# A change to a kernel

A Trainium2 kernel in Tile for eight cores. Each change is traced through the code before it is run; then its result is given, and at the end why.

## The inputs

From the reference program:

~~~python
D_MODEL = 1024
BATCH = 1
SEQ = 512
DEPTH = 1
FOX_HEADS = 8
FOX_HEAD_DIM = D_MODEL // 16
GLA_HEADS = 4
GLA_HEAD_K = D_MODEL // 16
GLA_HEAD_V = D_MODEL // 8
GLA_GATE_RANK = 16
GLA_GATE_TAU = 16.0
GLA_CHUNK = 64
Q_BLOCK = 128
FOX_W = FOX_HEADS * FOX_HEAD_DIM
GLA_KW = GLA_HEADS * GLA_HEAD_K
GLA_VW = GLA_HEADS * GLA_HEAD_V
D_MIX = FOX_W + GLA_VW
IN_SPLITS = (FOX_W, FOX_W, FOX_W, FOX_HEADS, GLA_KW, GLA_KW, GLA_VW, GLA_VW, GLA_GATE_RANK)
D_IN = FOX_W * 3 + FOX_HEADS + GLA_KW * 2 + GLA_VW * 2 + GLA_GATE_RANK
N_MEM = 256
MEM_HEADS = 4
MEM_HEAD_DIM = D_MODEL // MEM_HEADS
D_FF = 2816
MACARON_W = 0.5
RMS_EPS = 1e-6
kernel_name = "fox_gla_hymba_macaron_sandwich_layer"
_drawn_inputs = setup_float32
def setup_float32(seed: int = 0) -> dict:
    key = jax.random.key(0)
    ks = jax.random.split(key, 24)
    L = DEPTH
    return {
        "x": jax.random.normal(ks[0], (BATCH, SEQ, D_MODEL), jnp.float32),
        "mem": jax.random.normal(ks[1], (BATCH, N_MEM, D_MODEL), jnp.float32),
        "ffn1_g_pre": _gain(ks[2], (L, D_MODEL)),
        "ffn1_w_gu": _normal(ks[3], (L, D_MODEL, 2 * D_FF), D_MODEL ** -0.5),
        "ffn1_w_down": _normal(ks[4], (L, D_FF, D_MODEL), D_FF ** -0.5),
        "ffn1_g_post": _gain(ks[5], (L, D_MODEL)),
        "mix_g_pre": _gain(ks[6], (L, D_MODEL)),
        "mix_w_in": _normal(ks[7], (L, D_MODEL, D_IN), D_MODEL ** -0.5),
        "mix_w_a2": _normal(ks[8], (L, GLA_GATE_RANK, GLA_KW), GLA_GATE_RANK ** -0.5),
        "mix_b_a": _normal(ks[9], (L, GLA_KW), 0.1),
        "mix_b_f": _normal(ks[10], (L, FOX_HEADS), 0.1),
        "mix_g_gla": _gain(ks[11], (L, GLA_VW)),
        "mix_w_out": _normal(ks[12], (L, D_MIX, D_MODEL), D_MIX ** -0.5),
        "mix_g_post": _gain(ks[13], (L, D_MODEL)),
        "mem_g_pre": _gain(ks[14], (L, D_MODEL)),
        "mem_g_kv": _gain(ks[15], (L, D_MODEL)),
        "mem_w_q": _normal(ks[16], (L, D_MODEL, D_MODEL), D_MODEL ** -0.5),
        "mem_w_kv": _normal(ks[17], (L, D_MODEL, 2 * D_MODEL), D_MODEL ** -0.5),
        "mem_w_o": _normal(ks[18], (L, D_MODEL, D_MODEL), D_MODEL ** -0.5),
        "mem_g_post": _gain(ks[19], (L, D_MODEL)),
        "ffn2_g_pre": _gain(ks[20], (L, D_MODEL)),
        "ffn2_w_gu": _normal(ks[21], (L, D_MODEL, 2 * D_FF), D_MODEL ** -0.5),
        "ffn2_w_down": _normal(ks[22], (L, D_FF, D_MODEL), D_FF ** -0.5),
        "ffn2_g_post": _gain(ks[23], (L, D_MODEL)),
    }
def setup_float32(seed=0):
    import zlib
    import numpy as np
    out = dict(_drawn_inputs(seed))
    spreads = {}
    factors = {'ffn1_g_pre': 3.118,
     'ffn1_g_post': 4.366,
     'mix_b_a': 2.702,
     'mix_b_f': 4.321,
     'mix_g_gla': 5.984,
     'mix_g_post': 3.968,
     'mem_g_pre': 5.087,
     'mem_g_kv': 3.385,
     'mem_g_post': 17.116,
     'ffn2_g_pre': 31.357,
     'ffn2_g_post': 45.922}
    for name, (base, spread) in spreads.items():
        noise = np.random.default_rng([zlib.crc32(name.encode()), seed]).standard_normal(out[name].shape)
        drawn = base * np.exp(spread * noise) if base else spread * noise
        out[name] = __import__('jax').numpy.asarray(drawn.astype(out[name].dtype))
    for name, factor in factors.items():
        out[name] = (out[name] * factor).astype(out[name].dtype)
    return out
def setup_inputs():
    return {k: jnp.asarray(v).astype(jnp.bfloat16) for k, v in setup_float32(0).items()}
~~~

## The kernel

This version passes the check below. Lines that stand in the diff are not repeated here, as marked.

~~~python
import numpy as np
import ml_dtypes
from concourse import mybir, bass
BF = mybir.dt.bfloat16
F32 = mybir.dt.float32
F16 = mybir.dt.float16
ACT = mybir.ActivationFunctionType
ALU = mybir.AluOpType
EPS = 1e-6
G8 = [list(range(8))]
C4 = ("core_a", "core_b")
C8 = ("core_a", "core_b", "hbm")
def input_shard_spec():
    return {
        "mix_w_a2": (None, None, C4),
        "mix_b_a": (None, C4),
        "mix_b_f": (None, C8),
    }
def consts():
    i = np.arange(128)
# ... lines 21 to 27 stand in the diff
    with (
        tc.sbuf_pool(name="sb", bufs=1) as sb,
        tc.psum_pool(name="ps", bufs=1) as ps,
        tc.manual_schedule(engines={mybir.EngineType.PE, mybir.EngineType.SP, mybir.EngineType.DVE, mybir.EngineType.Activation}),
    ):
        build(tc, nc, ins, outs, sb, ps)
def build(tc, nc, ins, outs, sb, ps):
    V, S, P, T, SP = nc.vector, nc.scalar, nc.gpsimd, nc.tensor, nc.sync
    lo, hi = slice(0, 64), slice(64, 128)
    uid = [0]
    def nm(s):
        uid[0] += 1
        return f"{s}_{uid[0]}"
    def tl(shape, dt, name, tag=None):
        return sb.tile(shape, dt, name=name, tag=tag or name)
    def psb(b, shape=None, dt=F32):
        return ps.tile(shape or [128, 512], dt, name=nm("p"), tag=f"b{b}")
    def after(inst, dep):
        tc.add_manual_dep(inst.ins, dep.ins.name, mybir.DependencyInfo(mybir.DependencyClass.Sync, mybir.DependencyReason.DATA), reason="pace")
    hr = [tl([128, 8, 64], F16, f"hr{t}") for t in range(3)]
    ur = [tl([128, 8, 4, 64], F16, f"ur{j}") for j in range(2)]
    orc = tl([128, 8, 64], F16, "orc")
    kvr = tl([128, 8, 512], F16, "kvr")
    id_np, msk_np, pair_np = consts()
    id_d = nc.inline_tensor(id_np, name="idc")
    msk_d = nc.inline_tensor(msk_np, name="mskc")
    pair_d = nc.inline_tensor(pair_np, name="pairc")
    id16t = tl([128, 128], F16, "id16t")
# ... lines 56 to 63 stand in the diff
    V.memset(warm[:], 0.0)
    def preload(func):
        S.activation(warm[:], warm[:], func)
    zer = tl([128, 512], BF, "zer")
    V.memset(zer[:], 0.0)
    def heat(n, b):
        d = psb(b)
# ... lines 71 to 90 stand in the diff
        for g in range(2):
            for k in range(0, 8, 4):
                SP.dma_start(out=w[:, g, k:k + 4], in_=src[:, g, k:k + 4, bass.ds(pid * 352, 352)])
        return w
    def load_down(name, t):
        src = ins[name][0].rearrange("(R h) n -> h R n", R=8)
        m = 128 if t < 2 else 96
        w = tl([128, 8, 1024], BF, f"{name}{t}", f"dn{t}")
        return w, [
# ... lines 100 to 133 stand in the diff
                S.activation(sq[:], t[:], ACT.Square, accum_out=ssq[:, 0:1])
# ... lines 135 to 165 stand in the diff
        sems=14,
    ) as cc:
        sem = iter(cc.sems)
        def send(dst, src, **kw):
# ... lines 170 to 239 stand in the diff
                    out=uT[:, 4 * j:4 * j + 4, :].rearrange("p (c h) t -> p c h t", h=2),
                    in0=pt[:].rearrange("p (c h) t -> p c h t", h=2),
                    in1=gT[:, g:g + 8].rearrange("p (h c) -> p c h", h=2)[:, 2 * j:2 * j + 2, :].unsqueeze(3).broadcast_to([128, 2, 2, 64]),
                    op=ALU.mult,
                )
                if gather is not None:
                    send(gather[j][:].rearrange("p r k t -> p r (k t)"), uT[:, 4 * j:4 * j + 4, :].rearrange("p k t -> p (k t)"), repeat="R p f -> S p R f")
            return h, uT, last
        KS = [0, 4, 1, 5, 2, 6, 3, 7]
        slot = {k: s for s, k in enumerate(KS)}
# ... lines 250 to 290 stand in the diff
        for k in range(0, 8, 4):
            SP.dma_start(out=wgr[:, k:k + 4, :], in_=win_s[:, k:k + 4, 2568:3080])
        wout = tl([128, 8, 1024], BF, "wout", "wo")
        src = ins["mix_w_out"][0].rearrange("(g R p) n -> g p R n", g=2, p=64)
# ... lines 295 to 317 stand in the diff
            for j, k in enumerate(KS):
                T.matmul(pp[:], lhsT=w[:, k, :], rhs=urv(k), start=(j == 0), stop=(j == 7))
        def v_proj(i):
            for j, k in enumerate(KS):
                for b in range(2):
                    T.matmul(pv[b * 64:(b + 1) * 64, i, :], lhsT=ur[slot[k] // 4][:, 2 * i + b, slot[k] % 4, :], rhs=wv[:, k, :], start=(j == 0), stop=(j == 7))
        v_proj(0)
        v_proj(1)
        sp = tl([128, 512], F32, "sp", "ta")
        cs = tl([128, 512], F32, "cs")
        S.activation(sp[:], pz[:], ACT.Softplus, bias=nbfa[:], scale=-1.0)
        preload(ACT.Exp)
        V.tensor_tensor_scan(out=cs[:], data0=reset[:], data1=sp[:], initial=0.0, op0=ALU.mult, op1=ALU.subtract)
        cbc = tl([128, 512], F32, "cbc")
        V.tensor_copy(cbc[lo, :], cs[lo, :])
        P.tensor_copy(cbc[hi, :], cs[lo, :])
        fq = tl([64, 512], F16, "fq")
        fk = tl([64, 512], F16, "fk")
        S.activation(fk[:], pb[lo, :], ACT.Copy)
        eb = tl([128, 512], F32, "eb", "sg")
        enb = tl([128, 512], F32, "enb", "tb")
        S.activation(enb[hi, :], cs[hi, :], ACT.Exp, scale=-1.0 / 16)
        S.activation(eb[hi, :], cs[hi, :], ACT.Exp, scale=1.0 / 16)
        S.activation(fq[:], pa[lo, :], ACT.Copy, scale=-0.125)
        qd = tl([128, 512], F32, "qd")
        kd = tl([128, 512], F32, "kd")
        qh = tl([128, 512], F16, "qh", "hs0")
        ke = tl([128, 512], F16, "ke", "hs2")
        dsc = tl([128, 64, 8], F32, "dsc")
        vv = tl([128, 4, 128], F16, "vv")
        V.tensor_tensor(out=kd[hi, :], in0=pb[hi, :], in1=enb[hi, :], op=ALU.mult)
        V.scalar_tensor_tensor(out=qd[hi, :], in0=pa[hi, :], scalar=0.125, in1=eb[hi, :], op0=ALU.mult, op1=ALU.mult)
        dec = eb[hi, :].rearrange("p (c t) -> p c t", c=8)[:, :, 63:64]
        P.tensor_tensor(out=ke[hi, :].rearrange("p (c t) -> p c t", c=8), in0=kd[hi, :].rearrange("p (c t) -> p c t", c=8), in1=dec.broadcast_to([64, 8, 64]), op=ALU.mult)
        P.tensor_copy(dsc[hi], eb[hi, :].rearrange("p (c t) -> p t c", c=8)[:, 63:64, :].broadcast_to([64, 64, 8]))
        P.memset(dsc[hi, :, 0:1], 0.0)
        P.tensor_copy(qh[hi, :], qd[hi, :])
        scs = []
        for i in range(4):
            n = (i + 1) * 128
            sc = psb([0, 6, 7, 1][i])
# ... lines 359 to 372 stand in the diff
            ss = tl([128, 512], F32, nm("ss"), f"ss{i % 2}")
            mx = tl([128, 1], F32, nm("mx"), f"mx{i}")
            V.tensor_tensor_reduce(out=ss[:, 0:n], in0=scs[i][:, 0:n], in1=cbc[:, 0:n], scale=1.0, scalar=3e38, op0=ALU.add, op1=ALU.min, accum_out=mx[:])
            pr = tl([128, 512], F16, nm("pr"), ["pr0", "pr1", "pr2", "hs1"][i])
            ls = tl([128, 1], F32, nm("ls"), f"ls{i}")
            S.activation(pr[:, 0:n], ss[:, 0:n], ACT.Exp, bias=mx[:], scale=-1.0, accum_out=ls[:])
            prs.append(pr)
            lss.append(ls)
        def recip(i):
            rl = tl([128, 1], F32, nm("rl"), f"rl_{i}")
            V.reciprocal(rl[:], lss[i][:])
            dg = tl([128, 128], F16, nm("dg"), f"dg{i}")
            V.tensor_scalar(out=dg[:], in0=id16, scalar1=rl[:], scalar2=None, op0=ALU.mult)
            dgs.append(dg)
        pts = [None] * 4
        def turn(i):
            pT = psb([2, 6, 7, 1][i])
            for j in range(i + 1):
                T.matmul(pT[:, j * 128:(j + 1) * 128], lhsT=prs[i][:, j * 128:(j + 1) * 128], rhs=dgs[i][:], start=True, stop=True)
            pts[i] = (pT, tl([128, 512], F16, nm("pTs"), ["pTs0", "pTs1", "junk", "junk2"][i]))
# ... lines 393 to 462 stand in the diff
        grf = grp[hi].rearrange("p r t -> p (r t)")
# ... lines 464 to 478 stand in the diff
        T.matmul(pr_[hi].rearrange("p h t -> p (h t)"), lhsT=ones[lo, :], rhs=dh[:].rearrange("p h t -> p (h t)"), start=True, stop=True)
        V.tensor_tensor(
            out=orc[hi].rearrange("p (h j) t -> p h j t", j=2),
            in0=og[hi].rearrange("p (h j) t -> p h j t", j=2),
            in1=pr_[hi].unsqueeze(2).broadcast_to([64, 4, 2, 64]),
            op=ALU.mult,
# ... lines 485 to 520 stand in the diff
            for m in range(4):
                for j, k in enumerate(KS):
                    T.matmul(pq[:, m, :], lhsT=wq_[k // 4][:, k % 4, (hh * 4 + m) * 128:(hh * 4 + m + 1) * 128], rhs=u2T[:, slot[k], :], start=(j == 0), stop=(j == 7))
            V.tensor_scalar(out=qm[:, hh * 4:hh * 4 + 4], in0=pq[:], scalar1=1.0 / 16, scalar2=None, op0=ALU.mult)
        nmx = tl([128, 2], F32, "mem_nmx")
        pe = tl([128, 2, 256], F16, "mem_p", "pr0")
        lm = tl([128, 2], F32, "mem_l")
        rm = tl([128, 2], F32, "mem_r")
        PT = tl([128, 2, 2, 128], F16, "PT", "pr1")
        om = tl([128, 8, 64], F16, "om", "pTs0")
        pSs = []
        for hh in range(2):
            pS = psb(6 + hh, [128, 256])
            pSs.append(pS)
            for k in range(2):
                for par in range(2):
                    R = (hh * 2 + par) * 2 + k
                    T.matmul(pS[par * 64:(par + 1) * 64, :], lhsT=qm[:, R, :], rhs=kvr[:, R, 0:256], start=(k == 0), stop=(k == 1))
        for hh in range(2):
            V.tensor_reduce(out=nmx[:, hh:hh + 1], in_=pSs[hh][:], axis=mybir.AxisListType.X, op=ALU.max, negate=True)
            S.activation(pe[:, hh, :], pSs[hh][:], ACT.Exp, bias=nmx[:, hh:hh + 1], accum_out=lm[:, hh:hh + 1])
        preload(ACT.Silu)
        pPTs = []
        for hh in range(2):
            V.reciprocal(rm[:, hh:hh + 1], lm[:, hh:hh + 1])
            dg = tl([128, 128], F16, nm("dg"), f"dg{hh}")
            V.tensor_scalar(out=dg[:], in0=id16, scalar1=rm[:, hh:hh + 1], scalar2=None, op0=ALU.mult)
            pPT = psb(hh, [128, 2, 128])
            for i in range(2):
                T.matmul(pPT[:, i, :], lhsT=pe[:, hh, i * 128:(i + 1) * 128], rhs=dg[:], start=True, stop=True)
            (V.tensor_copy if hh == 0 else S.copy)(PT[:, hh], pPT[:])
        for hh in range(2):
            pO = psb(4 + hh, [128, 4, 64])
            for rr in range(4):
                R = hh * 4 + rr
# ... lines 556 to 567 stand in the diff
            if i == 0:
# ... lines 569 to 580 stand in the diff
            V.scalar_tensor_tensor(out=y[:, c * 256:c * 256 + 256], in0=fg[:, c * 256:c * 256 + 256], scalar=r[:], in1=h3[:, c * 256:c * 256 + 256], op0=ALU.mult, op1=ALU.add)
            send(ur[c][:].rearrange("p r k t -> p r (k t)"), y[:, c * 256:c * 256 + 256].bitcast(F16), repeat="R p f -> S p R f")
        for c in range(2):
            for h in range(2):
                (SP if h == 0 else S).dma_start(out=ov[h, c], in_=ur[c][h * 64:(h + 1) * 64].rearrange("p r k t -> p r (k t)").bitcast(BF))
~~~

## The check

Each version is built for the chip and then run in the instruction-level simulator with its race detector on. The run must end, and the outputs must be finite and agree with the reference within bounds. A version can fail by a data race, a semaphore race, a deadlock, NaN or inf, wrong values, a read of memory that it has not written, or a refusal by the build. The simulator fills memory that was never written with NaN and refuses most reads of bytes that still belong to an earlier tile. Tile gives a tile its slot at its first write; tiles of one tag take their slots in the order in which the code first writes them, while other ready work may be reordered; a deadlock over slots is found when the kernel is built.

## Change 1, to the kernel above

~~~diff
--- before.py
+++ after.py
@@ -21,7 +21,7 @@
     cmask = np.where(i[None, :] > i[:, None], 1e30, 0.0).astype(ml_dtypes.bfloat16)
     same = (i[:, None] // 64) == (i[None, :] // 64)
     gmask = np.where(same & (i[:, None] <= i[None, :]), 1.0, 0.0).astype(ml_dtypes.bfloat16)
-    pair = ((i[:, None] % 64) == (i[None, :] % 64)).astype(np.float32)
+    pair = ((i[:, None] % 64) == (i[None, :] % 64)).astype(np.float32) / 1024.0
     return np.eye(128).astype(np.float16), np.concatenate([cmask, gmask], axis=1), pair
 def kernel(tc, ins, outs):
     nc = tc.nc
@@ -56,8 +56,6 @@
     msk = tl([128, 256], BF, "msk")
     pairt = tl([128, 128], F32, "pairt")
     id16, cmask, gmask, pair = id16t[:], msk[:, 0:128], msk[:, 128:256], pairt[:]
-    epst = tl([128, 1], F32, "epst")
-    V.memset(epst[:], EPS)
     mhalf = tl([128, 256], F32, "mhalf")
     V.memset(mhalf[:], -0.5)
     warm = tl([128, 1], F32, "warm")
@@ -71,20 +69,27 @@
         for _ in range(n):
             T.matmul(d[:], lhsT=zer[:, 0:128], rhs=zer[:], start=True, stop=True)
     heat(14, 6)
+    onesr = tl([1, 128], F32, "onesr")
+    P.memset(onesr[:], 1.0)
+    epsr = tl([1, 8], F32, "epsr")
+    P.memset(epsr[:], 0.0)
+    P.memset(epsr[:, 0:1], EPS)
+    P.memset(epsr[:, 3:4], EPS)
+    P.memset(epsr[:, 4:5], EPS / 1024)
+    P.memset(epsr[:, 7:8], EPS)
     preload(ACT.Silu)
     x_d = ins["x"][0]
     xt = [tl([128, 1024], BF, f"xt{i}", ["ss0", "ss1", "ptmp", "ta"][i]) for i in range(4)]
     for i in range(4):
         SP.dma_start(out=xt[i][:], in_=x_d[i * 128:(i + 1) * 128, :])
     pid = SP.partition_id()
+    g1row = tl([8, 128], BF, "g1row")
+    S.dma_start(out=g1row[:], in_=ins["ffn1_g_pre"][0].rearrange("(k p) -> k p", p=128))
     S.dma_start(out=id16t[:], in_=id_d[:])
-    gain_rows = tl([56, 128], BF, "gain_rows")
-    V.memset(gain_rows[32:56, :], 0.0)
-    gnames = ["ffn1_g_pre", "mix_g_pre", "mem_g_pre", "mem_g_kv", "ffn2_g_pre"]
-    for j, n in enumerate(gnames):
-        S.dma_start(out=gain_rows[j * 8:(j + 1) * 8, :], in_=ins[n][0].rearrange("(k p) -> k p", p=128))
-    S.dma_start(out=gain_rows[40:48, 64:128], in_=ins["mix_g_gla"][0].rearrange("(k p) -> k p", p=64))
-    gi = {"ffn1": 0, "mix": 8, "mem": 16, "kv": 24, "ffn2": 32, "gla": 40}
+    gnames = ["mix_g_pre", "mem_g_pre", "mem_g_kv", "ffn2_g_pre"]
+    gi = {"mix": 0, "mem": 8, "kv": 16, "ffn2": 24, "gla": 32}
+    gain_rows = tl([40, 128], BF, "gain_rows")
+    V.memset(gain_rows[32:40, :], 0.0)
     def load_gu(name):
         w = tl([128, 2, 8, 352], BF, name, "gu")
         src = ins[name][0].rearrange("(k p) (g n) -> p g k n", p=128, g=2)
@@ -100,34 +105,62 @@
             (lambda r=r: SP.dma_start(out=w[0:m, r:r + 4, :], in_=src[t * 128:t * 128 + m, r:r + 4, :]))
             for r in (0, 4)
         ]
-    gu1 = load_gu("ffn1_w_gu")
-    dn1, dn1_go = zip(*(load_down("ffn1_w_down", t) for t in range(3)))
-    dn1_go[0][0]()
-    dn1_go[0][1]()
     def load_gain_bc(name, tag):
         g = tl([128, 512], BF, name, tag)
         for h in range(2):
             SP.dma_start(out=g[h * 64:(h + 1) * 64, :], in_=ins[name][0:1, h * 512:(h + 1) * 512].broadcast_to([64, 512]))
         return g
+    gu1 = load_gu("ffn1_w_gu")
+    xown = tl([128, 512], BF, "xown")
+    for h in range(2):
+        SP.dma_start(out=xown[h * 64:(h + 1) * 64, :], in_=x_d[bass.ds(pid * 64, 64), h * 512:(h + 1) * 512])
+    win_s = ins["mix_w_in"][0].rearrange("(k p) n -> p k n", p=128)
+    wa = tl([128, 8, 128], BF, "wa")
+    wb = tl([128, 8, 128], BF, "wb")
+    wv = tl([128, 8, 128], BF, "wv")
+    wz = tl([128, 8, 1], BF, "wz")
+    wga = tl([128, 8, 16], BF, "wga")
+    wd = tl([128, 8, 128], BF, "wd")
+    wa2 = tl([16, 64], BF, "wa2")
+    bfa = tl([128, 1], BF, "bfa")
+    head = pid // 2
+    SP.dma_start(out=wz[:], in_=win_s[:, :, bass.ds(pid + 1536, 1)])
+    SP.dma_start(out=pairt[:], in_=pair_d[:])
+    gp_ffn1 = load_gain_bc("ffn1_g_post", "gpa")
+    for j, n in enumerate(gnames):
+        S.dma_start(out=gain_rows[j * 8:(j + 1) * 8, :], in_=ins[n][0].rearrange("(k p) -> k p", p=128))
+    S.dma_start(out=gain_rows[32:40, 64:128], in_=ins["mix_g_gla"][0].rearrange("(k p) -> k p", p=64))
+    S.dma_start(out=wa2[:], in_=ins["mix_w_a2"][0])
+    S.dma_start(out=bfa[lo, :], in_=ins["mix_b_f"][0:1, 0:1].broadcast_to([64, 1]))
+    S.dma_start(out=bfa[hi, :], in_=ins["mix_b_a"][0].rearrange("(p o) -> p o", o=1))
+    S.dma_start(out=wga[:], in_=win_s[:, :, 3080:3096])
+    dn1, dn1_go = zip(*(load_down("ffn1_w_down", t) for t in range(3)))
+    dn1_go[0][0]()
+    dn1_go[0][1]()
+    dn1_go[1][0]()
     ones = tl([128, 64], F16, "ones")
     P.memset(ones[:], 1.0)
+    at = tl([128, 4, 128], F16, "at")
+    P.memset(at[:], 0.0)
     vz = tl([128, 4, 2, 64], F16, "vz")
     P.memset(vz[:], 0.0)
     reset = tl([128, 512], F32, "reset")
     P.memset(reset[:], 1.0)
     P.memset(reset[hi, :].rearrange("p (c t) -> p c t", c=8)[:, :, 0:1], 0.0)
-    gps = psb(7, [128, 56])
-    T.matmul(gps[:], lhsT=gain_rows[:], rhs=id16[0:56, 0:56], start=True, stop=True)
-    gT = tl([128, 56], F32, "gT")
-    V.tensor_copy(gT[:], gps[:])
-    def rsqrt(ssq, scale, eps, parts=slice(0, 128), w=1):
-        v = tl([128, w], F32, nm("rv"), f"rv{w}")
-        r = tl([128, w], F32, nm("rr"), f"rr{w}")
+    def gains(rows, n, name, b):
+        gps = psb(b, [128, n])
+        T.matmul(gps[:], lhsT=rows[:], rhs=id16[0:n, 0:n], start=True, stop=True)
+        g = tl([128, n], F32, name)
+        V.tensor_copy(g[:], gps[:])
+        return g
+    def rsqrt(ssq, scale, eps, parts=slice(0, 128), w=1, tag=""):
+        v = tl([128, w], F32, nm("rv"), f"rv{w}{tag}")
+        r = tl([128, w], F32, nm("rr"), f"rr{w}{tag}")
         V.tensor_scalar(out=v[parts, :], in0=ssq, scalar1=scale, scalar2=eps, op0=ALU.mult, op1=ALU.add)
         P.tensor_tensor(out=r[parts, :], in0=v[parts, :], in1=mhalf[parts, 0:w], op=ALU.pow)
         return r
-    def norm_T(ts, g, dst, banks, stats):
-        ssq = tl([128, 2], F32, nm("ssq"), stats)
+    def norm_T(ts, g, dst, banks, name):
+        ssq = tl([128, 2], F32, nm("ssq"), name)
         for i, t in enumerate(ts):
             sq = tl([128, 1024], BF, nm("sq"), ["gate", "dsc"][i])
             if i == 0:
@@ -135,31 +168,48 @@
             else:
                 V.tensor_tensor_reduce(out=sq[:], in0=t[:], in1=t[:], scale=1.0, scalar=0.0, op0=ALU.mult, op1=ALU.add, accum_out=ssq[:, 1:2])
         yield
-        r = rsqrt(ssq[:], 1.0 / 1024, EPS, w=2)
+        r = rsqrt(ssq[:], 1.0 / 1024, EPS, w=2, tag=name)
+        yield
         drs = []
         for i in range(2):
             dr = tl([128, 128], F16, nm("dr"), f"dr{i}")
             V.tensor_scalar(out=dr[:], in0=id16, scalar1=r[:, i:i + 1], scalar2=None, op0=ALU.mult)
             drs.append(dr)
+        yield
+        pts = [psb(banks[b], [128, 2, 256]) for b in range(4)]
         for b in range(4):
-            pt = psb(banks[b], [128, 2, 256])
             for kk in range(2):
                 k = b * 2 + kk
                 for i in range(2):
-                    T.matmul(pt[:, kk, i * 128:(i + 1) * 128], lhsT=ts[i][:, k * 128:(k + 1) * 128], rhs=drs[i][:], start=True, stop=True)
+                    T.matmul(pts[b][:, kk, i * 128:(i + 1) * 128], lhsT=ts[i][:, k * 128:(k + 1) * 128], rhs=drs[i][:], start=True, stop=True)
+        yield
+        for b in range(4):
             if b % 2 == 0:
-                V.tensor_tensor(out=dst[:, b * 2:b * 2 + 2, :], in0=pt[:], in1=gT[:, g + b * 2:g + b * 2 + 2].unsqueeze(2).broadcast_to([128, 2, 256]), op=ALU.mult)
+                V.tensor_tensor(out=dst[:, b * 2:b * 2 + 2, :], in0=pts[b][:], in1=g[:, b * 2:b * 2 + 2].unsqueeze(2).broadcast_to([128, 2, 256]), op=ALU.mult)
             else:
                 for kk in range(2):
                     k = b * 2 + kk
-                    S.activation(dst[:, k, :], pt[:, kk, :], ACT.Copy, scale=gT[:, g + k:g + k + 1])
+                    S.activation(dst[:, k, :], pts[b][:, kk, :], ACT.Copy, scale=g[:, k:k + 1])
         yield
     xT = tl([128, 8, 512], F16, "xT", "wqa")
-    xn = [norm_T(xt[2 * i:2 * i + 2], gi["ffn1"], xT[:, :, i * 256:(i + 1) * 256], range(4 * i, 4 * i + 4), f"xssq{i}") for i in range(2)]
-    next(xn[0])
-    next(xn[0])
-    next(xn[1])
-    next(xn[1])
+    g1T = None
+    xns = []
+    for i in range(2):
+        xns.append(lambda i=i: norm_T(xt[2 * i:2 * i + 2], g1T, xT[:, :, i * 256:(i + 1) * 256], range(4 * i, 4 * i + 4), f"xssq{i}"))
+    xn = []
+    a = None
+    g1T = gains(g1row, 8, "g1T", 7)
+    a, b = xns[0](), xns[1]()
+    next(a)
+    next(a)
+    next(b)
+    next(a)
+    next(b)
+    next(a)
+    next(a)
+    next(b)
+    next(b)
+    next(b)
     with tc.collective(
         replica_groups=G8,
         shared_outs=[t[:] for t in hr] + [u[:] for u in ur] + [orc[:], kvr[:]],
@@ -170,70 +220,81 @@
             s = next(sem)
             inc = cc.remote_dma_broadcast_einops(dst, src, remote_sem=s, **kw)
             cc.wait_inc(s, inc, acquire=[dst])
-        def ffn_gu(gu, rhs_of, ks, paced, split):
+        def ffn_gu(gu, rhs_of, ks, paced, split, extra={}):
             for t in range(3):
                 m = 128 if t < 2 else 96
                 pgu = [psb(2 * t), psb(2 * t + 1)]
                 for cols in ([slice(0, 256), slice(256, 512)] if split and t == 0 else [slice(0, 512)]):
                     for g in range(2):
                         for j, k in enumerate(ks):
-                            mm = T.matmul(pgu[g][0:m, cols], lhsT=gu[:, g, k, t * 128:t * 128 + m], rhs=rhs_of(k, cols), start=(j == 0), stop=(j == 7))
-                for go in paced[t]:
-                    after(go(), mm)
+                            T.matmul(pgu[g][0:m, cols], lhsT=gu[:, g, k, t * 128:t * 128 + m], rhs=rhs_of(k, cols), start=(j == 0), stop=(j == 7))
                 sg = tl([128, 512], F32, nm("sg"), "sg")
                 hs = tl([128, 8, 64], F16, nm("hs"), f"hs{t}")
                 S.activation(sg[0:m, :], pgu[0][0:m, :], ACT.Silu)
-                V.scalar_tensor_tensor(out=hs[0:m].rearrange("p s k -> p (s k)"), in0=pgu[1][0:m, :], scalar=1.0 / 64, in1=sg[0:m, :], op0=ALU.mult, op1=ALU.mult)
+                hw = V.scalar_tensor_tensor(out=hs[0:m].rearrange("p s k -> p (s k)"), in0=pgu[1][0:m, :], scalar=1.0 / 64, in1=sg[0:m, :], op0=ALU.mult, op1=ALU.mult)
                 send(hr[t][0:m], hs[0:m], rearrange="R p S k -> S p R k")
+                for go in paced[t]:
+                    after(go(), hw)
+                if t in extra:
+                    extra[t]()
+        def own_mm(halves, lhsT, rhs, first, last):
+            for c in range(2):
+                for h in range(2):
+                    T.matmul(halves[c][h * 64:(h + 1) * 64, :], lhsT=lhsT, rhs=rhs[:, h * 512 + c * 256:h * 512 + c * 256 + 256], start=first, stop=last)
         def ffn_down(dn):
-            out_ps = psb(6)
+            f = [psb(6, [128, 256]), psb(7, [128, 256])]
             n = 0
             for t in range(3):
                 m = 128 if t < 2 else 96
                 for r in range(8):
-                    for h in range(2):
-                        T.matmul(out_ps[h * 64:(h + 1) * 64, :], lhsT=hr[t][0:m, r, :], rhs=dn[t][0:m, r, h * 512:(h + 1) * 512], start=(n == 0), stop=(n == 23))
+                    own_mm(f, hr[t][0:m, r, :], dn[t][0:m, r, :], n == 0, n == 23)
                     n += 1
-            return out_ps
+            return f
         def res_ssq(st, res):
             junk = tl([128, 512], BF, nm("junk"), "junk")
             S.activation(junk[:], res[:], ACT.Square, accum_out=st[:, 3:4])
         def stats(n):
-            return tl([128, 4], F32, f"st{n}")
-        def gained(f_ps, gpost):
+            return tl([128, 5], F32, f"st{n}")
+        def sums(f, res, st, gpost, ff, b, full=True):
+            tot = psb(b, [128, 4])
+            T.matmul(tot[:], lhsT=onesr[:], rhs=epsr[:, 4:8] if ff else epsr[:, 0:4], start=True, stop=False)
             fg = tl([128, 512], F32, nm("fg"), "ptmp")
-            V.tensor_tensor(out=fg[:], in0=f_ps[:], in1=gpost[:], op=ALU.mult)
-            return fg
-        def sq_of_f(st, f_ps):
-            junk = tl([128, 512], BF, nm("junk"), "junk")
-            S.activation(junk[:], f_ps[:], ACT.Square, accum_out=st[:, 0:1])
-        def r_of(tot, ff):
-            return rsqrt(tot, 4.0 / 1024, EPS / 1024) if ff else rsqrt(tot, 1.0 / 1024, EPS)
-        def post_pre(f_ps, res, st, gpost, ff, tag, g, gather=None):
-            sq_of_f(st, f_ps)
-            fg = gained(f_ps, gpost)
-            junk = tl([128, 512], BF, nm("junk"), "junk")
-            S.activation(junk[:], fg[:], ACT.Square, accum_out=st[:, 1:2])
-            junk2 = tl([128, 512], BF, nm("junk"), "junk2")
-            V.tensor_tensor_reduce(out=junk2[:], in0=fg[:], in1=res[:], scale=2.0, scalar=0.0, op0=ALU.mult, op1=ALU.add, accum_out=st[:, 2:3])
-            tot = psb(7, [128, 4])
-            T.matmul(tot[:], lhsT=pair, rhs=st[:], start=True, stop=True)
+            for c in range(2):
+                junk = tl([128, 512], BF, nm("junk"), "junk")
+                S.activation(junk[:, 0:256], f[c][:], ACT.Square, scale=2.0 if ff else 1.0, accum_out=st[:, 4 * c:4 * c + 1])
+                o = slice(256 - c * 256, 512 - c * 256)
+                V.tensor_tensor(out=fg[:, o], in0=f[1 - c][:], in1=gpost[:, o], op=ALU.mult)
+            if full:
+                junk = tl([128, 512], BF, nm("junk"), "junk")
+                S.activation(junk[:], fg[:], ACT.Square, accum_out=st[:, 1:2])
+                junk2 = tl([128, 512], BF, nm("junk"), "junk2")
+                V.tensor_tensor_reduce(out=junk2[:], in0=fg[:], in1=res[:], scale=2.0, scalar=0.0, op0=ALU.mult, op1=ALU.add, accum_out=st[:, 2:3])
+            T.matmul(tot[:, 0:1], lhsT=pair, rhs=st[:, 4:5], start=False, stop=False)
+            n = 4 if full else 1
+            T.matmul(tot[:, 0:n], lhsT=pair, rhs=st[:, 0:n], start=False, stop=True)
             tots = tl([128, 4], F32, nm("tots"), "tots")
-            V.tensor_copy(tots[:], tot[:])
-            r = r_of(tots[:, 0:1], ff)
+            V.tensor_copy(tots[:, 0:n], tot[:, 0:n])
+            r = tl([128, 1], F32, nm("r1"), "r1")
+            P.tensor_tensor(out=r[:], in0=tots[:, 0:1], in1=mhalf[:, 0:1], op=ALU.pow)
+            return fg, tots, r
+        def post_pre(f, res, st, gpost, ff, tag, g, banks, gather=None, fill=None):
+            fg, tots, r = sums(f, res, st, gpost, ff, banks[0])
             q1 = tl([128, 1], F32, nm("q1"), "q1")
             q2 = tl([128, 1], F32, nm("q2"), "q2")
-            V.scalar_tensor_tensor(out=q1[:], in0=tots[:, 1:2], scalar=r[:], in1=tots[:, 2:3], op0=ALU.mult, op1=ALU.add)
-            V.scalar_tensor_tensor(out=q2[:], in0=q1[:], scalar=r[:], in1=tots[:, 3:4], op0=ALU.mult, op1=ALU.add)
-            r2 = rsqrt(q2[:], 1.0 / 1024, EPS)
+            r2 = tl([128, 1], F32, nm("r2"), "r2")
+            P.tensor_scalar(out=q1[:], in0=tots[:, 1:2], scalar1=r[:], scalar2=tots[:, 2:3], op0=ALU.mult, op1=ALU.add)
+            P.tensor_scalar(out=q2[:], in0=q1[:], scalar1=r[:], scalar2=tots[:, 3:4], op0=ALU.mult, op1=ALU.add)
+            P.tensor_tensor(out=r2[:], in0=q2[:], in1=mhalf[:, 0:1], op=ALU.pow)
             h = tl([128, 512], F16, nm("h"), tag)
             V.scalar_tensor_tensor(out=h[:], in0=fg[:], scalar=r[:], in1=res[:], op0=ALU.mult, op1=ALU.add)
             dr = tl([128, 128], F16, nm("dr"), "dr0")
             V.tensor_scalar(out=dr[:], in0=id16, scalar1=r2[:], scalar2=None, op0=ALU.mult)
+            if fill is not None:
+                fill()
             uT = tl([128, 8, 64], F16, nm("uT"), "uT")
             last = None
             for j in range(2):
-                pt = psb(j, [128, 4, 64])
+                pt = psb(banks[1 + j], [128, 4, 64])
                 for c in range(2):
                     T.matmul(pt[:, 2 * c:2 * c + 2, :].rearrange("p h t -> p (h t)"), lhsT=h[:, (2 * j + c) * 128:(2 * j + c + 1) * 128], rhs=dr[:], start=True, stop=True)
                 last = V.tensor_tensor(
@@ -250,41 +311,41 @@
         def urv(k, cols=None):
             s = slot[k]
             return ur[s // 4][:, :, s % 4, :]
-        ffn_gu(gu1, lambda k, cols: xT[:, k, cols], range(8), [[dn1_go[1][0]], [dn1_go[1][1], dn1_go[2][0]], [dn1_go[2][1]]], True)
-        xown = tl([128, 512], BF, "xown")
-        SP.dma_start(out=pairt[:], in_=pair_d[:])
-        for h in range(2):
-            SP.dma_start(out=xown[h * 64:(h + 1) * 64, :], in_=x_d[bass.ds(pid * 64, 64), h * 512:(h + 1) * 512])
-        gp_ffn1 = load_gain_bc("ffn1_g_post", "gpa")
-        win_s = ins["mix_w_in"][0].rearrange("(k p) n -> p k n", p=128)
-        wa = tl([128, 8, 128], BF, "wa")
-        wb = tl([128, 8, 128], BF, "wb")
-        wv = tl([128, 8, 128], BF, "wv")
-        wz = tl([128, 8, 1], BF, "wz")
-        wga = tl([128, 8, 16], BF, "wga")
-        wd = tl([128, 8, 128], BF, "wd")
-        wa2 = tl([16, 64], BF, "wa2")
-        bfa = tl([128, 1], BF, "bfa")
-        head = pid // 2
-        SP.dma_start(out=wga[:], in_=win_s[:, :, 3080:3096])
-        SP.dma_start(out=wz[:], in_=win_s[:, :, bass.ds(pid + 1536, 1)])
-        SP.dma_start(out=wa2[:], in_=ins["mix_w_a2"][0])
-        SP.dma_start(out=bfa[lo, :], in_=ins["mix_b_f"][0:1, 0:1].broadcast_to([64, 1]))
-        SP.dma_start(out=bfa[hi, :], in_=ins["mix_b_a"][0].rearrange("(p o) -> p o", o=1))
+        wgaT = tl([16, 8, 128], BF, "wgaT", "tb")
+        nbfa = tl([128, 1], F32, "nbfa")
+        st1 = stats(1)
+        def fold_a():
+            for j in range(2):
+                gtp = psb(6 + j, [16, 4, 128])
+                for k in range(4):
+                    T.matmul(gtp[:, k, :], lhsT=wga[:, 4 * j + k, :], rhs=id16, start=True, stop=True)
+                if j == 0:
+                    V.tensor_copy(wgaT[:, 0:4, :], gtp[:])
+                else:
+                    S.copy(wgaT[:, 4:8, :], gtp[:])
+        def fold_b():
+            gep = psb(0, [128, 8, 64])
+            for k in range(8):
+                T.matmul(gep[:, k, :], lhsT=wgaT[:, k, :], rhs=wa2[:], start=True, stop=True)
+            V.tensor_copy(wd[:, :, 64:128], gep[:])
+            V.tensor_copy(wd[:, :, 0:64], wz[:].broadcast_to([128, 8, 64]))
+            V.tensor_scalar(out=nbfa[:], in0=bfa[:], scalar1=-1.0, scalar2=None, op0=ALU.mult)
+            res_ssq(st1, xown)
+        gT = gains(gain_rows, 40, "gT", 5)
+        ffn_gu(gu1, lambda k, cols: xT[:, k, cols], range(8), [[dn1_go[1][1]], [dn1_go[2][0]], [dn1_go[2][1]]], True, {0: fold_a, 1: fold_b})
         for dst, off in (
             (wa[:, :, 0:64], pid * 64), (wa[:, :, 64:128], head * 64 + 1544),
             (wb[:, :, 0:64], pid * 64 + 512), (wb[:, :, 64:128], head * 64 + 1800),
             (wv[:, :, 0:64], pid * 64 + 1024), (wv[:, :, 64:128], pid * 64 + 2056),
         ):
             SP.dma_start(out=dst, in_=win_s[:, :, bass.ds(off, 64)])
-        st1 = stats(1)
-        res_ssq(st1, xown)
+        f1 = ffn_down(dn1)
+        heat(4, 3)
+        h1, u1T, sent1 = post_pre(f1, xown, st1, gp_ffn1, True, "h1", gi["mix"], [0, 1, 2], ur, lambda: heat(9, 3))
         preload(ACT.Softplus)
-        f1 = ffn_down(dn1)
-        h1, u1T, sent1 = post_pre(f1, xown, st1, gp_ffn1, True, "h1", gi["mix"], ur)
-        heat(6, 5)
+        heat(12, 3)
         wgr = tl([128, 8, 512], BF, "wgr", "wqb")
-        mt_ = [tl([128, 1024], BF, f"mt{i}", ["cs", "cbc"][i]) for i in range(2)]
+        mt_ = [tl([128, 1024], BF, f"mt{i}", ["mt0", "mt1"][i]) for i in range(2)]
         wkv = tl([128, 8, 256], BF, "wkv")
         wkv_s = ins["mem_w_kv"][0].rearrange("(k p) (g n) -> p k g n", p=128, g=2)
         after(SP.dma_start(out=msk[:], in_=msk_d[:]), sent1)
@@ -295,23 +356,15 @@
         for r in range(0, 8, 4):
             for g in range(2):
                 SP.dma_start(out=wout[g * 64:(g + 1) * 64, r:r + 4, :], in_=src[g, :, r:r + 4, :])
-        wgaT = tl([16, 8, 128], BF, "wgaT", "tb")
-        for j in range(2):
-            gtp = psb(2 + j, [16, 4, 128])
-            for k in range(4):
-                T.matmul(gtp[:, k, :], lhsT=wga[:, 4 * j + k, :], rhs=id16, start=True, stop=True)
-            if j == 0:
-                V.tensor_copy(wgaT[:, 0:4, :], gtp[:])
-            else:
-                S.copy(wgaT[:, 4:8, :], gtp[:])
-        gep = psb(4, [128, 8, 64])
-        for k in range(8):
-            T.matmul(gep[:, k, :], lhsT=wgaT[:, k, :], rhs=wa2[:], start=True, stop=True)
-        V.tensor_copy(wd[:, :, 64:128], gep[:])
-        V.tensor_copy(wd[:, :, 0:64], wz[:].broadcast_to([128, 8, 64]))
-        nbfa = tl([128, 1], F32, "nbfa")
-        V.tensor_scalar(out=nbfa[:], in0=bfa[:], scalar1=-1.0, scalar2=None, op0=ALU.mult)
-        heat(4, 5)
+        for i in range(2):
+            SP.dma_start(out=mt_[i][:], in_=ins["mem"][0, i * 128:(i + 1) * 128, :])
+        for g in range(2):
+            SP.dma_start(out=wkv[:, :, g * 128:(g + 1) * 128], in_=wkv_s[:, :, g, bass.ds(pid * 128, 128)])
+        gp_mix = load_gain_bc("mix_g_post", "gpb")
+        wq_ = [tl([128, 4, 1024], BF, f"wq{i}", ["wqa", "wqb"][i]) for i in range(2)]
+        wq_s = ins["mem_w_q"][0].rearrange("(k p) n -> p k n", p=128)
+        for k in range(0, 4, 2):
+            SP.dma_start(out=wq_[0][:, k:k + 2, :], in_=wq_s[:, k:k + 2, :])
         pz, pa, pb = psb(1), psb(2), psb(3)
         pv = psb(4, [128, 4, 128])
         for w, pp in ((wd, pz), (wb, pb), (wa, pa)):
@@ -359,14 +412,16 @@
             scs.append(sc)
             T.matmul(sc[:, 0:n], lhsT=fq[:, i * 128:n], rhs=fk[:, 0:n], start=True, stop=False)
             T.matmul(sc[:, i * 128:n], lhsT=id16, rhs=cmask, start=False, stop=True)
-        pat = psb(5)
-        for i in range(4):
-            T.matmul(pat[:, i * 128:(i + 1) * 128], lhsT=kd[hi, i * 128:(i + 1) * 128], rhs=qd[hi, i * 128:(i + 1) * 128], start=True, stop=True)
         v_proj(2)
         v_proj(3)
         pkt = psb(3, [128, 4, 64], F16)
         for i in range(4):
             T.transpose(pkt[:, i, :], ke[hi, i * 128:(i + 1) * 128], id16[hi, hi])
+        pat = psb(5, [128, 4, 64])
+        for i in range(4):
+            for b in range(2):
+                c = slice((2 * i + b) * 64, (2 * i + b) * 64 + 64)
+                T.matmul(pat[b * 64:(b + 1) * 64, i, :], lhsT=kd[hi, c], rhs=qd[hi, c], start=True, stop=True)
         prs, dgs, lss = [], [], []
         def softmax(i):
             n = (i + 1) * 128
@@ -393,70 +448,55 @@
         def turned(i):
             pT, o = pts[i]
             n = (i + 1) * 128
-            (V.tensor_copy if i % 2 == 0 else S.copy)(o[:, 0:n], pT[:, 0:n])
-        at = tl([128, 4, 128], F16, "at", "kvs")
+            S.copy(o[:, 0:n], pT[:, 0:n])
         ken = tl([128, 4, 64], F16, "ken")
         softmax(0)
         softmax(1)
+        S.copy(vv[:], pv[:])
         softmax(2)
         recip(0)
-        S.copy(vv[:, 0:2], pv[:, 0:2])
+        V.tensor_copy(ken[:], pkt[:])
+        for b in range(2):
+            V.tensor_copy(vz[b * 64:(b + 1) * 64, :, b, :], vv[b * 64:(b + 1) * 64, :, 64:128])
         softmax(3)
         recip(1)
-        S.copy(vv[:, 2:4], pv[:, 2:4])
-        V.tensor_tensor(out=at[:], in0=pat[:].rearrange("p (i t) -> p i t", i=4), in1=gmask.unsqueeze(1).broadcast_to([128, 4, 128]), op=ALU.mult)
-        V.tensor_copy(ken[:], pkt[:])
+        turn(0)
+        psc = psb(0, [128, 64, 8])
+        for i in range(4):
+            T.matmul(psc[hi, :, 2 * i:2 * i + 2].rearrange("p v b -> p b v"), lhsT=ken[:, i, :], rhs=vz[:, i, :, :], start=True, stop=True)
+        turn(1)
+        turned(0)
         recip(2)
         for b in range(2):
-            P.tensor_copy(vz[b * 64:(b + 1) * 64, :, b, :], vv[b * 64:(b + 1) * 64, :, 64:128])
-        turn(0)
-        turn(1)
-        turned(0)
+            V.tensor_tensor(out=at[b * 64:(b + 1) * 64, :, b * 64:(b + 1) * 64], in0=pat[b * 64:(b + 1) * 64], in1=gmask[b * 64:(b + 1) * 64, b * 64:(b + 1) * 64].unsqueeze(1).broadcast_to([64, 4, 64]), op=ALU.mult)
         turned(1)
         recip(3)
         turn(2)
+        turn(3)
         turned(2)
-        psc = psb(0, [128, 64, 8])
-        for i in range(4):
-            T.matmul(psc[hi, :, 2 * i:2 * i + 2].rearrange("p v b -> p b v"), lhsT=ken[:, i, :], rhs=vz[:, i, :, :], start=True, stop=True)
         stt = tl([128, 64, 8], F16, "stt")
         V.tensor_tensor_scan(out=stt[hi].rearrange("p v c -> p (v c)"), data0=dsc[hi].rearrange("p v c -> p (v c)"), data1=psc[hi].rearrange("p v c -> p (v c)"), initial=0.0, op0=ALU.mult, op1=ALU.add)
-        turn(3)
         turned(3)
         pxo = psb(4)
         def fox_pv(i):
             n = (i + 1) * 128
             for j in range(i + 1):
                 T.matmul(pxo[lo, i * 128:n], lhsT=vv[:, j, 0:64], rhs=pts[i][1][:, j * 128:(j + 1) * 128], start=(j == 0), stop=(j == i))
+        grp = psb(5, [128, 8, 64])
+        for r in range(8):
+            for j, k in enumerate(KS):
+                T.matmul(grp[hi, r, :], lhsT=wgr[:, k, r * 64:(r + 1) * 64], rhs=u1T[:, slot[k], :], start=(j == 0), stop=(j == 7))
         oT = tl([128, 512], F16, "oT")
         fox_pv(0)
         fox_pv(1)
         fox_pv(2)
         fox_pv(3)
-        pgo = psb(5)
+        pgo = psb(7)
         for i in range(4):
             T.matmul(pgo[hi, i * 128:(i + 1) * 128], lhsT=vv[:, i, 64:128], rhs=at[:, i, :], start=True, stop=False)
             for c in (2 * i, 2 * i + 1):
                 if c:
                     T.matmul(pgo[hi, c * 64:(c + 1) * 64], lhsT=stt[hi, :, c - 1], rhs=qh[hi, c * 64:(c + 1) * 64], start=False, stop=(c % 2 == 1))
-        S.copy(oT[lo, :], pxo[lo, :])
-        osent = V.tensor_copy(oT[hi, :], pgo[hi, :])
-        send(orc[:], oT[:].rearrange("p (s k) -> p s k", s=8), rearrange="R p S k -> S p R k")
-        for i in range(2):
-            ld = SP.dma_start(out=mt_[i][:], in_=ins["mem"][0, i * 128:(i + 1) * 128, :])
-            if i == 0:
-                after(ld, osent)
-        for g in range(2):
-            SP.dma_start(out=wkv[:, :, g * 128:(g + 1) * 128], in_=wkv_s[:, :, g, bass.ds(pid * 128, 128)])
-        gp_mix = load_gain_bc("mix_g_post", "gpb")
-        wq_ = [tl([128, 4, 1024], BF, f"wq{i}", ["wqa", "wqb"][i]) for i in range(2)]
-        wq_s = ins["mem_w_q"][0].rearrange("(k p) n -> p k n", p=128)
-        for k in range(0, 8, 2):
-            SP.dma_start(out=wq_[k // 4][:, k % 4:k % 4 + 2, :], in_=wq_s[:, k:k + 2, :])
-        grp = psb(1, [128, 8, 64])
-        for r in range(8):
-            for j, k in enumerate(KS):
-                T.matmul(grp[hi, r, :], lhsT=wgr[:, k, r * 64:(r + 1) * 64], rhs=u1T[:, slot[k], :], start=(j == 0), stop=(j == 7))
         g1 = tl([128, 512], F32, "g1", "ta")
         g2 = tl([128, 512], F32, "g2", "tb")
         gate = tl([128, 8, 64], F32, "gate")
@@ -464,15 +504,28 @@
         S.activation(g1[hi, :], grf, ACT.Tanh, scale=0.5)
         V.scalar_tensor_tensor(out=g2[hi, :], in0=g1[hi, :], scalar=1.0, in1=grf, op0=ALU.add, op1=ALU.mult)
         P.tensor_tensor(out=gate[hi], in0=g2[hi, :].rearrange("p (r t) -> p r t", r=8), in1=gT[hi, gi["gla"]:gi["gla"] + 8].unsqueeze(2).broadcast_to([64, 8, 64]), op=ALU.mult)
+        S.copy(oT[lo, :], pxo[lo, :])
+        osent = V.tensor_copy(oT[hi, :], pgo[hi, :])
+        send(orc[:], oT[:].rearrange("p (s k) -> p s k", s=8), rearrange="R p S k -> S p R k")
+        for k in range(4, 8, 2):
+            ld = SP.dma_start(out=wq_[1][:, k - 4:k - 2, :], in_=wq_s[:, k:k + 2, :])
+            if k == 4:
+                after(ld, osent)
+        memT = tl([128, 8, 256], F16, "memT")
+        mn = norm_T(mt_, gT[:, gi["kv"]:gi["kv"] + 8], memT, [0, 1, 2, 4], "mssq")
+        next(mn)
+        next(mn)
         osq = tl([128, 8, 64], F16, "osq", "fq")
         S.activation(osq[hi], orc[hi], ACT.Square)
-        pn = psb(2, [64, 4])
+        pn = psb(5, [64, 4])
         for h in range(4):
             for j in range(2):
                 T.matmul(pn[:, h:h + 1], lhsT=osq[hi, 2 * h + j, :], rhs=ones[hi, 0:1], start=(j == 0), stop=(j == 1))
-        rg = rsqrt(pn[:], 4.0 / 128, 4.0 * EPS, parts=lo, w=4)
         og = tl([128, 8, 64], F32, "og", "ta")
         V.tensor_tensor(out=og[hi], in0=orc[hi], in1=gate[hi], op=ALU.mult)
+        rg = rsqrt(pn[:], 4.0 / 128, 4.0 * EPS, parts=lo, w=4)
+        next(mn)
+        next(mn)
         dh = tl([64, 4, 64], F16, "dh")
         V.tensor_tensor(out=dh[:], in0=id16[lo, 0:64].unsqueeze(1).broadcast_to([64, 4, 64]), in1=rg[lo, :].unsqueeze(2).broadcast_to([64, 4, 64]), op=ALU.mult)
         pr_ = psb(6, [128, 4, 64])
@@ -485,36 +538,38 @@
         )
         st2 = stats(2)
         res_ssq(st2, h1)
-        mp = psb(3)
+        next(mn)
+        mp = [psb(3, [128, 256]), psb(7, [128, 256])]
         for r in range(8):
-            for h in range(2):
-                T.matmul(mp[h * 64:(h + 1) * 64, :], lhsT=orc[:, r, :], rhs=wout[:, r, h * 512:(h + 1) * 512], start=(r == 0), stop=(r == 7))
+            own_mm(mp, orc[:, r, :], wout[:, r, :], r == 0, r == 7)
+        kvp = psb(5)
+        for k in range(8):
+            T.matmul(kvp[:, 0:256], lhsT=wkv[:, k, 0:128], rhs=memT[:, k, :], start=(k == 0), stop=(k == 7))
+        for i in range(2):
+            for k in range(8):
+                T.matmul(kvp[:, 256 + i * 128:384 + i * 128], lhsT=memT[:, k, i * 128:(i + 1) * 128], rhs=wkv[:, k, 128:256], start=(k == 0), stop=(k == 7))
+        kvs = tl([128, 512], F16, "kvs")
+        st3 = stats(3)
         wo = tl([128, 8, 1024], BF, "wo", "wo")
         wo_s = ins["mem_w_o"][0].rearrange("(k p) n -> p k n", p=128)
-        for k in range(0, 8, 2):
-            SP.dma_start(out=wo[:, k:k + 2, :], in_=wo_s[:, k:k + 2, :])
+        kv_inst = []
+        def kv_out():
+            kv_inst.append(S.copy(kvs[:], kvp[:]))
+            heat(6, 4)
+        def load_wo(ks):
+            return [SP.dma_start(out=wo[:, k:k + 2, :], in_=wo_s[:, k:k + 2, :]) for k in ks]
+        load_wo([0, 2])
+        h2, u2T, _ = post_pre(mp, h1, st2, gp_mix, False, "h2", gi["mem"], [0, 1, 2], None, kv_out)
+        send(kvr[:], kvs[:], repeat="R p f -> S p R f")
+        res_ssq(st3, h2)
+        rest = load_wo([4, 6])
+        after(rest[0], kv_inst[0])
         gp_mem = load_gain_bc("mem_g_post", "gpa")
         gu2 = load_gu("ffn2_w_gu")
         gp_ffn2 = load_gain_bc("ffn2_g_post", "gpb")
         dn2, dn2_go = zip(*(load_down("ffn2_w_down", t) for t in range(3)))
         for go in dn2_go[0]:
             go()
-        memT = tl([128, 8, 256], F16, "memT")
-        mn = norm_T(mt_, gi["kv"], memT, [2, 4, 5, 6], "mssq")
-        next(mn)
-        next(mn)
-        h2, u2T, _ = post_pre(mp, h1, st2, gp_mix, False, "h2", gi["mem"])
-        kvp = psb(2)
-        for k in range(8):
-            T.matmul(kvp[:, 0:256], lhsT=wkv[:, k, 0:128], rhs=memT[:, k, :], start=(k == 0), stop=(k == 7))
-        for i in range(2):
-            for k in range(8):
-                T.matmul(kvp[:, 256 + i * 128:384 + i * 128], lhsT=memT[:, k, i * 128:(i + 1) * 128], rhs=wkv[:, k, 128:256], start=(k == 0), stop=(k == 7))
-        kvs = tl([128, 512], F16, "kvs")
-        S.copy(kvs[:], kvp[:])
-        send(kvr[:], kvs[:], repeat="R p f -> S p R f")
-        st3 = stats(3)
-        res_ssq(st3, h2)
         qm = tl([128, 8, 64], F16, "qm", "pTs1")
         for hh in range(2):
             pq = psb(4 + hh, [128, 4, 64])
@@ -556,12 +611,12 @@
                 for i in range(2):
                     T.matmul(pO[:, rr, :], lhsT=kvr[:, R, 256 + i * 128:384 + i * 128], rhs=PT[:, hh, i, (rr // 2) * 64:(rr // 2) * 64 + 64], start=(i == 0), stop=(i == 1))
             (V.tensor_copy if hh == 0 else S.copy)(om[:, hh * 4:hh * 4 + 4], pO[:])
-        cp = psb(3)
+        cp = [psb(3, [128, 256]), psb(2, [128, 256])]
         for k in range(8):
-            for h in range(2):
-                T.matmul(cp[h * 64:(h + 1) * 64, :], lhsT=om[:, k, :], rhs=wo[:, k, h * 512:(h + 1) * 512], start=(k == 0), stop=(k == 7))
-        h3, u3T, sent3 = post_pre(cp, h2, st3, gp_mem, False, "h1", gi["ffn2"], ur)
-        heat(8, 5)
+            own_mm(cp, om[:, k, :], wo[:, k, :], k == 0, k == 7)
+        heat(4, 4)
+        h3, u3T, sent3 = post_pre(cp, h2, st3, gp_mem, False, "h1", gi["ffn2"], [0, 1, 6], ur, lambda: heat(9, 4))
+        heat(12, 4)
         rest = dn2_go[1] + dn2_go[2]
         for i, go in enumerate(rest[:2]):
             ld = go()
@@ -569,12 +624,8 @@
                 after(ld, sent3)
         ffn_gu(gu2, urv, KS, [[rest[2]], [rest[3]], []], False)
         f2 = ffn_down(dn2)
-        st4 = stats(4)
-        sq_of_f(st4, f2)
-        fg = gained(f2, gp_ffn2)
-        tot = psb(7, [128, 1])
-        T.matmul(tot[:], lhsT=pair, rhs=st4[:, 0:1], start=True, stop=True)
-        r = r_of(tot[:], True)
+        heat(4, 3)
+        fg, _, r = sums(f2, None, stats(4), gp_ffn2, True, 0, full=False)
         ov = outs[0][0].rearrange("(r t) (h c n) -> h c t r n", r=8, h=2, c=2)
         y = tl([128, 512], BF, "y")
         for c in range(2):
~~~

### Trace

1. Hunks in order.
 - Constants: `pair` is divided by 1024; `epst` goes; `onesr` [1,128] and `epsr` [1,8] arrive, filled by Pool.
 - Gains: `g1row` [8,128] is split off; `gain_rows` becomes [40,128]; `gi` is renumbered.
 - Loads: `xown`, `wz`, `pairt`, `gp_ffn1`, `wa2`, `bfa`, `wga` and three of six `dn1` pieces move forward; `at` gets its own tag and a memset.
 - `norm_T`: takes a gain AP, has five yields, and its stats tags are per name.
 - `ffn_gu`: paces on `hw`, calls `extra`; `own_mm` splits outputs over two banks; `sums` replaces the old sums and accumulates eps, `st[:, 4:5]` and `st[:, 0:n]` in one bank.
 - `fold_a` and `fold_b` use banks 6, 7 and 0; `mt_`, `wkv`, `gp_mix` and `wq_[0]` load earlier, with `mt_` on new tags.
 - Attention: `pat` is [128,4,64] in bank 5, `grp` moves to bank 5, `pgo` to bank 7, `turned` is all ScalarE.
 - The mem norm `mn` moves ahead of the `og` product; `kvp` goes to bank 5; `wo` loads are split; the tail uses `sums(..., full=False)`.

2. Does a removed name still have a use? `epst`, `gained`, `sq_of_f` and `r_of` have no remaining use in the printed or diffed lines. The `gi` values match the row order: mix 0, mem 8, kv 16, ffn2 24, gla 32. `gain_rows[32:40, 64:128]` is transposed onto partitions 64–127, where `gT[hi, 32:40]` reads it. Closed.

3. Are all the summed columns written? `st` has five columns. With `full`, column 0 comes from c=0, column 4 from c=1, columns 1 and 2 from the full block, and column 3 from `res_ssq`. Without `full`, only 0 and 4 are read and n=1. `tot` is opened by the `onesr`/`epsr` matmul over four columns with `start=True`, so later matmuls without start accumulate, as the Trainium skill's PSUM page states for `has_written`. Values: for the FFN, `scale=2.0` inside Square gives 4f², over 1024, plus EPS/1024, the old expression. The second norm's EPS comes from columns 3 and 7. The arithmetic agrees.

4. Column split. `own_mm` sends h*512+c*256 to `halves[c]` at rows h*64. In `sums`, c=0 writes `fg[:, 256:512]` from `f[1]`, and c=1 writes `fg[:, 0:256]` from `f[0]`. Both halves of `fg` are filled.

5. First norms. Yields are: squares, rsqrt, `drs`, matmuls, evacuation. The calls give a:1, a:2, b:1, a:3, b:2, a:4, a:5, b:3, b:4, b:5. The second `dr0` waits for a's matmuls, which stand earlier on PE. The "gate" and "dsc" squares have no readers, so b's squares get the slots once a's are written. `g1T` is set before the lambdas run. No blockage here.

6. Folds. `fold_a` runs after t=0 and takes banks 6 and 7, whose norm tiles were evacuated earlier. `fold_b` runs after t=1 and takes bank 0, last read by `Silu` of t=0. `wga`, `wa2`, `wz` and `bfa` are all loaded earlier in code. The paced `dn1` pieces wait for `hw`, whose inputs need no later SP load. Closed by `[[dn1_go[1][1]], [dn1_go[2][0]], [dn1_go[2][1]]]`, which with the three early calls makes six.

7. Attention banks. `pat` in bank 5 is read by the `at` products before `grp` takes bank 5. `pgo` in bank 7 follows `pts[2]`, read by `turned(2)`. `at` off-diagonal blocks come from `P.memset(at[:], 0.0)`. These hold.

8. The moved norm. Code order after the gate is now:
 `P.tensor_tensor(out=gate[hi], ...)`, the `oT` copies and send, `mn = norm_T(mt_, ...)`, `next(mn)`, `next(mn)`, then `osq`, the `pn` matmuls and `V.tensor_tensor(out=og[hi], in0=orc[hi], in1=gate[hi], op=ALU.mult)`.
 Which slots do `mn`'s squares need? `sq = tl([128, 1024], BF, nm("sq"), ["gate", "dsc"][i])`: for i=0 the tag is "gate". `gate = tl([128, 8, 64], F32, "gate")` takes its name as tag, so it has the same tag. The pool has `bufs=1`, and both tiles are 2048 bytes per partition, so there is one slot.

9. Who holds that slot? `gate` is first written by Pool before the `mn` square in code, so it takes the slot first. Its last reader is the `og` product on VectorE. The slot is free for `sq` only after `og`.

10. Who waits for `sq`? The i=0 branch is `S.activation(sq[:], t[:], ACT.Square, accum_out=ssq[:, 0:1])`. The second `next(mn)` runs `r = rsqrt(ssq[:], 1.0 / 1024, EPS, w=2, tag=name)`, whose first instruction is `V.tensor_scalar(out=v[parts, :], in0=ssq, ...)`. It reads both columns, so it needs the ScalarE square to finish.

11. Can VectorE run `og` ahead of that `tensor_scalar`? `tc.manual_schedule` lists `EngineType.DVE` and `EngineType.Activation`, so both keep code order. On VectorE the sequence is: `osent` copy, `tensor_tensor_reduce` for i=1 (tag "dsc", released after the `stt` scan), `tensor_scalar` of `mn`, then `og`. The cycle is:
 - ScalarE `sq` waits for the "gate" slot, thus for `og`;
 - `og` stands behind `tensor_scalar` on VectorE;
 - `tensor_scalar` waits for `ssq[:, 0:1]` from ScalarE `sq`.
 There is a second loop: `og` also needs the `orc` arrival, but that send stands before and is not the block.

12. Did the old order have this? There `mn` was created after `og`, `pr_` and the `mp` matmuls, so `og` had already been queued on VectorE ahead of `mn`'s `tensor_scalar`, and the slot came free. Only the move closes the loop. Could `sq` take the slot before `gate`? Tiles of one tag are first written in code order, and `gate` is first. The cycle stands on every schedule.

13. Remaining places. `mn` banks 0, 1, 2, 4 last held `psc`, `pts[3]`, `pts[0]` and `pxo`, all read earlier. `mp` takes 3 and 7 after `pkt` and `pgo`. `kvp` takes 5 after `pn`, read by `rg`'s `tensor_scalar`. Pool's `tensor_scalar` on `tots` and `r` touches only SBUF. Fourteen sends still use fourteen semaphores. No further fault is found.

14. Weighing. Arithmetic, banks and initialisation hold; the shared "gate" slot does not. The cycle ScalarE square → `og` → VectorE order → ScalarE square does not depend on timing, and since slots are assigned while building, it should be met at the build, before any run. The forecast is a deadlock over the "gate" slot.

Verdict before the run: it deadlocks (chance of passing: 3 in 100).

### Result

The version deadlocked.

~~~text
concourse.bass_interp.DeadlockException: Deadlock detected!
Tile sq_110_935 (needed by I-936, InstActivation from kernel.py::167) is waiting for a slot of tag 'gate' of pool 'sb' (bufs=1); all of that tag's slots are held by gate_923.
Tile wo_1059 (needed by I-1060, InstDMACopy from kernel.py::560) is waiting for a slot of tag 'wo' (without tag= or offset=, a tile's tag is its name) of pool 'sb' (bufs=1); all of that tag's slots are held by wout_594.
If the tiles on a line above must be live at the same time, raise bufs= for their tag or give some of them another tag.
Core 0, ins I-941, InstTensorScalarPtr from kernel.py::159 deadlocked waiting for instruction I-936, InstActivation from kernel.py::167 to complete in instruction I-941
Core 0, ins I-942, InstTensorTensor from kernel.py::160 deadlocked waiting for instruction I-941, InstTensorScalarPtr from kernel.py::159 to complete in instruction I-942
Core 0, ins I-944, InstActivation from kernel.py::519 deadlocked waiting for instruction I-936, InstActivation from kernel.py::167 to start in instruction I-944
Core 0, ins I-946, InstMatmult from kernel.py::523 deadlocked waiting for instruction I-944, InstActivation from kernel.py::519 to complete in instruction I-946
Core 0, ins I-947, InstMatmult from kernel.py::523 deadlocked waiting for instruction I-944, InstActivation from kernel.py::519 to complete in instruction I-947
Core 0, ins I-947, InstMatmult from kernel.py::523 deadlocked waiting for instruction I-946, InstMatmult from kernel.py::523 to start in instruction I-947
Core 0, ins I-948, InstMatmult from kernel.py::523 deadlocked waiting for instruction I-947, InstMatmult from kernel.py::523 to start in instruction I-948
Core 0, ins I-949, InstMatmult from kernel.py::523 deadlocked waiting for instruction I-948, In
~~~

## Trying a fix

Steps 8 to 11 found it: sq_110_935, needed by I-936, waits for gate_923, while I-941, queued before `og`, waits for I-936. The wo_1059 line follows: `wout`'s readers stand behind. The cut message shows no second cause. `gate` needs a slot no norm square uses.

~~~diff
--- before.py
+++ after.py
@@ -500,5 +500,5 @@
         g1 = tl([128, 512], F32, "g1", "ta")
         g2 = tl([128, 512], F32, "g2", "tb")
-        gate = tl([128, 8, 64], F32, "gate")
+        gate = tl([128, 8, 64], F32, "gate", "ss0")
         grf = grp[hi].rearrange("p r t -> p (r t)")
         S.activation(g1[hi, :], grf, ACT.Tanh, scale=0.5)
~~~

The "ss0" slot has the same 2048 bytes per partition. Its earlier tiles, `xt[0]` and the scores of softmax 0 and 2, are read before `gate` is written, and no later tile takes it. The memory norm's square then finds "gate" free, with the early norm kept and no space added. The remaining risk is a race or wrong value in this large change that the deadlock hid; the banks, sums and send order recounted give none. Chance of passing: 87 in 100.

The patched version passed the check.

The run confirms that the circle was the only fault this check met; the patched version was not run on a chip. The patch cures the fault: the early memory norm stays and no slot is added. `gate` now follows the readers of the earlier "ss0" tiles, which already stand before it in the code. The square with tag "dsc" needs no mending, since the last reader of the `dsc` tile, the `stt` scan, stands before the norm on VectorE.

## Why change 1 failed

The rule is in the message: a tile waits while all of its tag's slots are held. On an in-order engine, with a single-slot tag, the holder's last reader therefore has to be queued before the next tile's writer and before any instruction that waits for that writer. Before the change the norm's instructions followed the `og` product in the code, so that order held.

On a chip. The build stops while the instructions are being ordered, so no program exists and nothing reaches a chip.

The trace in hindsight. The forecast was right, by the right cause. Steps 9 to 11 decided it.

Step 1 is false where it has three `dn1` pieces move forward: of the three called early only `dn1_go[1][0]` does, while the two of `dn1_go[0]` already stood right after `gu1` and now follow more loads. Step 11 is false where it calls the `orc` arrival "a second loop": it is a plain dependency of `og`, and no loop passes through it.

The count of fourteen sends in step 13 holds: six from the two `ffn_gu` calls, four from the two gathers, one each for `orc` and `kvr`, and two for `y`. The patched version shows that the lines of steps 3 to 7 hide no fault that this check meets.

To carry over. When a block that borrows a single-slot tag is moved up, check that every reader of the tag's current holder is queued, on its in-order engine, before the borrower's write and before any instruction that waits for that write.
